# A change to a kernel

A Trainium2 kernel in raw Bass. Each change is traced through the code before it is run; then its result is given, and at the end why.

## The inputs

From the reference program:

~~~python
D_MODEL = 1024
BATCH = 1
SEQ = 256
DEPTH = 2
GRID_W = 64
CTX_LEN = 256
N_MIXERS = 2
RET_HEADS = 4
RET_QK_DIM = D_MODEL // RET_HEADS
RET_V_DIM = 2 * D_MODEL // RET_HEADS
RET_CHUNK = 128
NAT_HEAD_DIM = 32
NAT_HEADS = D_MODEL // NAT_HEAD_DIM
NAT_WIN_ROWS = 8
NAT_WIN_COLS = 16
MLP_HIDDEN = 4 * D_MODEL
ROPE_BASE = 10000.0
LN_EPS = 1e-5
DN_ALPHA = (2.0 * DEPTH) ** 0.25
DN_BETA = (8.0 * DEPTH) ** -0.25
N_RET_LAYERS = (DEPTH + 1) // 2
N_NAT_LAYERS = DEPTH // 2
PLE_DIM = 256
D_FF = 2752
M_HEADS = 4
M_HEAD_DIM = 256
M_WIDTH = M_HEADS * M_HEAD_DIM
M_CHUNK = 64
CONV_K = 4
A_Q_HEADS = 16
A_KV_HEADS = 4
A_HEAD_DIM = 64
A_GROUP = A_Q_HEADS // A_KV_HEADS
A_WIDTH = A_Q_HEADS * A_HEAD_DIM
A_KV_WIDTH = A_KV_HEADS * A_HEAD_DIM
WINDOW = 128
A_BLOCK = 128
EPS = 1e-6
N_IN = 4 * M_WIDTH + 2 * M_HEADS + A_WIDTH + 2 * A_KV_WIDTH + 2 * D_MODEL
_drawn_inputs = setup_inputs
def setup_inputs(seed=0):
    out = dict(first_inputs(seed))
    for name, value in second_inputs(seed + 1).items():
        if name != "x":
            out[name + "_2"] = value
    return out
def setup_inputs(seed=0):
    import zlib
    import numpy as np
    out = dict(_drawn_inputs(seed))
    spreads = {}
    factors = {'ada_b': 3.061,
     'nat_rpb': 8.0,
     'ffn1_norm_2': 3.969,
     'mix_norm_2': 3.4,
     'm_conv_b_2': 52.312,
     'm_igate_b_2': 200.0,
     'm_out_norm_2': 5.407,
     'a_q_norm_2': 8.0,
     'a_k_norm_2': 8.0,
     'a_sinks_2': 39.318,
     'ffn2_norm_2': 4.056,
     'ple_norm_2': 36.355}
    for name, (base, spread) in spreads.items():
        noise = np.random.default_rng([zlib.crc32(name.encode()), seed]).standard_normal(out[name].shape)
        drawn = base * np.exp(spread * noise) if base else spread * noise
        out[name] = jnp.asarray(drawn.astype(out[name].dtype))
    for name, factor in factors.items():
        out[name] = (out[name] * factor).astype(out[name].dtype)
    return out
~~~

## The kernel

This version passes the check below. Parts that the changes do not touch are left out, as marked.

~~~python
from contextlib import ExitStack
import numpy as np
import concourse.bass as bass
from concourse import mybir
F32 = mybir.dt.float32
F32R = mybir.dt.float32r
ALU = mybir.AluOpType
ACT = mybir.ActivationFunctionType
AX = mybir.AxisListType.X
P = 128
D = 1024
KT = D // P
# ... lines 13 to 26 left out
RET_V = 512
# ... lines 28 to 47 left out
C_ID, C_ROPE, C_WIN, C_PAIR, C_HEAD, C_ABS, C_REL, C_MF, C_MB, C_TRI = 0, 128, 264, 328, 330, 334, 718, 1102, 1486, 1870
# ... lines 49 to 76 left out
class Signal:
    def __init__(self, sem, name, unit=1):
        self.sem, self.name, self.unit = sem, name, unit
        self.sent = self.taken = 0
    def up(self):
        self.sent += self.unit
        return self.unit
# ... lines 84 to 88 left out
    def next(self, n=1):
        self.taken += n * self.unit
        return self.at(self.taken)
def build(nc, a, out):
    now = {"layer": 0}
    with ExitStack() as ctx:
# ... lines 95 to 97 left out
        def signal(name, unit=1):
            signals[name] = Signal(ctx.enter_context(nc.semaphore(name)), name, unit)
# ... lines 100 to 104 left out
        X = sb("X", [P, 4, D])
# ... lines 106 to 120 left out
        ident = cst[:, C_ID:C_ID + P]
        U = X[:, 2:4, :]
# ... lines 123 to 177 left out
        bank = {"last": [None] * 8}
        owned = {"act": 0, "dve": 0, "mod": 0, "soft": 0, "val": 0}
        freed = {"act": act_out, "dve": dve_out, "mod": mod_ready, "soft": soft_out, "val": val_out}
        def unit(key):
            return units[now["layer"], key]
        def open_unit(pe, key, owner, b=None):
            b = b if b is not None else min((k for k in range(8) if not bank["last"][k] or "full" in bank["last"][k]),
                                            key=lambda k: bank["last"][k]["full"] if bank["last"][k] else 0)
            last = bank["last"][b]
            if last:
                pe.wait_ge(freed[last["owner"]].sem, freed[last["owner"]].at(last["freed"]))
            assert (now["layer"], key) not in units, key
            bank["last"][b] = units[now["layer"], key] = {"bank": b, "owner": owner}
            return psum[:, b, :]
        def close_unit(key, ins):
            u = unit(key)
            owned[u["owner"]] += 1
            u["freed"] = owned[u["owner"]]
            ins.then_inc(psum_full.sem, psum_full.up())
            u["full"] = psum_full.sent
            u["need"], u["taken"] = len(split_blocks), len(blocks)
        def out_of(key):
            return freed[unit(key)["owner"]].sem
        def emptied(key):
            return freed[unit(key)["owner"]].at(unit(key)["freed"])
        def filled(key):
            return psum_full.at(unit(key)["full"])
        def bank_of(key):
            return psum[:, unit(key)["bank"], :]
# ... lines 207 to 231 left out
        def release(s, ins=None, key=None):
            if key is None:
                ins.then_inc(weights_used.sem, weights_used.up())
            split_blocks[s]["release"] = (weights_used, weights_used.sent) if key is None else (psum_full, unit(key)["full"])
# ... lines 236 to 256 left out
        rv, rg, rs = view(6400, 4, RET_V), view(8448, 4, RET_V), view(10496, 6, T)
# ... lines 258 to 260 left out
        n_bias = [view(10752, 4, 384), X[:, 2:4, :].rearrange("p a n -> p (a n)")[:, 0:1536].rearrange("p (h n) -> p h n", h=4)] + \
# ... lines 262 to 333 left out
        def _(pe):
# ... lines 335 to 340 left out
            def transposes(key, owner, tiles, b=None):
                o = open_unit(pe, key, owner, b)
                at = 0
                for t in tiles:
                    n, m = t.shape
                    ins = pe.transpose(o[0:m, at:at + n], t, ident[0:n, 0:n])
                    at += n
                close_unit(key, ins)
            def tokens_by_features(name, kts, col0, ncols, tts, oh, ol, owner, mkblock, split_k=None, after=None, ready=None, mid=None,
                                   each=None, chunks=None, order=None):
                split_k = split_k or [(k, min(4, kts - k)) for k in range(0, kts, 4)]
                outs = {}
                for b, (c, i) in enumerate(order or [(c, i) for c in range(ncols // BANK) for i in range(len(split_k))]):
                    k0, kn_ = split_k[i]
                    wh, wl, n = take_block(pe, mkblock(k0, kn_, col0 + (chunks[c] if chunks else c) * BANK, BANK))
                    for tt in tts:
                        if k0 == 0:
                            outs[c, tt] = open_unit(pe, (name, c, tt), owner)
                        for k in range(kn_):
                            kt = k0 + k
                            if ready and c == 0 and tt == tts[0]:
                                pe.wait_ge(out_of(ready(kt)), emptied(ready(kt)))
                            ins = mm3(outs[c, tt], oh(kt, tt), ol(kt, tt), wh[:, k, :], wl[:, k, :],
                                      kt == 0, kt == kts - 1)
                        if kt == kts - 1:
                            close_unit((name, c, tt), ins)
                        if mid and b == 0 and tt == tts[0]:
                            mid()
                        if each and tt != tts[-1]:
# ... lines 370 to 372 left out
                    else:
                        release(n, key=(name, c, tts[-1]))
# ... lines 375 to 378 left out
            def features_by_tokens(name, col0, ntiles, n_tok, owner, mkblock, base=0, after=None, ready=None):
                for g in range(ntiles // 2):
                    wh, wl, n = take_block(pe, mkblock(0, KT, col0 + g * 2 * P, 2 * P))
                    keys = [(name, base + 2 * g + j) for j in range(2)]
                    outs = {}
                    arriving = ready is not None and g == 0
                    for kt, j in [(kt, j) for kt in range(KT) for j in range(2)] if arriving else [(kt, j) for j in range(2) for kt in range(KT)]:
                        if arriving and j == 0:
                            pe.wait_ge(out_of(ready(kt)), emptied(ready(kt)))
                        if kt == 0:
                            outs[j] = open_unit(pe, keys[j], owner)
                        ins = mm3(outs[j][:, 0:n_tok], wh[:, kt, j * P:(j + 1) * P], wl[:, kt, j * P:(j + 1) * P],
                                  xh[:, kt, 0:n_tok], xl[:, kt, 0:n_tok], kt == 0, kt == KT - 1)
                        if kt == KT - 1:
                            close_unit(keys[j], ins)
                    key = keys[1]
                    release(n, key=key)
                    if after:
                        after(g)
            def modulation(layer, part, n):
                r, block = take_raw(pe, a["ada_w"][layer][2 * n * P:2 * (n + 1) * P, part * D:(part + 1) * D]
                                    .rearrange("(k p) n -> p k n", p=P))
                key = ("ada", layer, part)
                o = open_unit(pe, key, "act") if n == 0 else bank_of(key)
                for j in range(4):
                    kt = 2 * n + j // 2
                    ins = mm(o[32 * j:32 * j + 32, :], silc[:, 2 * kt:2 * kt + 32], r[:, j * BANK:(j + 1) * BANK], n == 0, n == 3)
                if n < 3:
                    ins.then_inc(weights_used.sem, weights_used.up())
                    block["release"] = (weights_used, weights_used.sent)
                else:
                    close_unit(key, ins)
                    block["release"] = (psum_full, unit(key)["full"])
            def modulation_columns(layer, part):
                rows = ("ada", layer, part)
                pe.wait_ge(out_of(rows), emptied(rows))
                transposes(("mod", layer, part), "mod", [mod_rows[layer][:, m * P:(m + 1) * P] for m in range(4)])
            def gates(layer, part, streams):
                pe.wait_ge(out_of(("mod", layer, part)), emptied(("mod", layer, part)))
                for s in range(streams):
                    for c in range(2):
                        key = ("gate", layer, part, s, c)
                        o = open_unit(pe, key, "act")
                        for j in range(4):
                            col = mod[:, layer, part, 4 * c + j, s:s + 1]
                            ins = mm(o[:, j * P:(j + 1) * P], col.to_broadcast([P, P]), ident, True, True)
                        close_unit(key, ins)
            def features_of(name, src, tts, some=None, banks=None):
                per = 4 // len(tts)
                for u in some or range(KT // per):
                    transposes((name, u), "dve", [src[:, tt, kt * P:(kt + 1) * P]
                                                  for kt in range(per * u, per * u + per) for tt in tts],
                               banks[u] if banks else None)
                return lambda kt: (name, kt // per)
            def vectors(i):
                now["layer"] = i + 1
                pe.wait_ge(lay_in.sem, lay_in.at(16 * N_LAYER_DMAS * (i + 1)))
                transposes(("lvec",), "act", [l_rows[0:V_ROWS, :]])
            def turn_normed(name, tiles):
                per = 4 // tiles
                for tt in range(tiles):
                    pe.wait_ge(x_ready.sem, x_ready.next())
                    for u in range(KT // per):
                        o = open_unit(pe, (name, u), "dve") if tt == 0 else bank_of((name, u))
                        for j in range(per):
                            at = (j * tiles + tt) * P
                            ins = pe.transpose(o[:, at:at + P], X[:, tt, (per * u + j) * P:(per * u + j + 1) * P], ident)
                        if tt == tiles - 1:
                            close_unit((name, u), ins)
                return lambda kt: (name, kt // per)
            def mlp(layer, tts, ready):
                n_tok = len(tts) * P
                for c in range(MLP_CHUNKS):
                    last = c == MLP_CHUNKS - 1
                    in_up = {1: 0, 3: 1} if layer == 0 else {}
                    in_down = {0: 2, 1: 3} if layer == 0 else {}
                    more_up = {2: {0: 0, 2: 1}, 3: {0: 2, 2: 3}}.get(c, {}) if layer == 0 else {}
                    def in_last_down(b):
                        if layer == 0 and b in (0, 2):
                            modulation_columns(1, 4 if b == 0 else 3)
                        if layer == 1 and b == 0:
                            vectors(0)
                            now["layer"] = 0
                    features_by_tokens(("up", layer), c * D, KT, n_tok, "dve",
                                       lambda *k: wblock(a["mlp_w1"][layer], *k), base=c * KT,
                                       after=lambda b: (b in in_up and modulation(1, c, in_up[b]), b in more_up and modulation(1, 4, more_up[b])),
                                       ready=ready if c == 0 else None)
                    tokens_by_features(("down", layer, c), KT, 0, D, tts, hid(yh, n_tok), hid(yl, n_tok), "dve",
                                       lambda k0, kn_, c0, cn: wblock(a["mlp_w2"][layer], c * KT + k0, kn_, c0, cn),
                                       after=lambda b: (b in in_down and modulation(1, c, in_down[b]), last and in_last_down(b)),
                                       ready=lambda kt: (("up", layer), c * KT + kt))
                    if layer == 0 and not last:
                        modulation_columns(1, c)
            pe.wait_ge(const_in.sem, const_in.at(16))
            pe.wait_ge(rows_in.sem, rows_in.at(16 * 4))
# ... lines 474 to 487 stand in the diff
            ask_block(wb(0, KT, 0, 2 * P))
            modulation(0, 1, 3)
            modulation_columns(0, 1)
            features_of("h0", X, range(4), range(5, KT), {k: unit(u)["bank"] for k, u in
                                                         ((5, ("ada", 0, 1)), (6, ("mod", 0, 0)), (7, ("mod", 0, 1)))})
            for h in range(RET_HEADS):
                features_by_tokens(("rq", h), h * T, 2, 2 * T, "dve", wb, ready=ready if h == 0 else None)
                modulation(0, 2 + h, 0)
                features_by_tokens(("rk", h), D + h * T, 2, 2 * T, "dve", wb)
                modulation(0, 2 + h, 1)
                tokens_by_features(("rv", h), KT, 2 * D + h * RET_V, RET_V, range(4), x_op(xh), x_op(xl), "act", wb,
                                   after=lambda b: modulation(0, 2 + h, 2 + b))
                pe.wait_ge(out_of((("rk", h), 1)), emptied((("rk", h), 1)))
                pe.wait_ge(out_of((("rv", h), 0, 3)), emptied((("rv", h), 0, 3)))
                for s in range(4):
                    n = T if s < 2 else 2 * T
                    o = open_unit(pe, ("rs", h, s), "dve")
                    for d in range(2):
                        ins = mm(o[:, 0:n], rk[:, d, s * P:(s + 1) * P], rq[:, d, 0:n], d == 0, d == 1)
                    close_unit(("rs", h, s), ins)
                if h == 0:
                    pe.wait_ge(ln_rows_in.sem, ln_rows_in.at(32))
                    transposes(("ln",), "dve", [W[0:64, P:2 * P]])
                modulation_columns(0, 2 + h)
                pe.wait_ge(out_of(("rs", h, 3)), emptied(("rs", h, 3)))
                for tt in range(4):
                    o = open_unit(pe, ("ro", h, tt), "dve")
                    if tt < 2:
                        pairs = [(s, rs[:, s, tt * P:(tt + 1) * P]) for s in range(4)]
                    else:
                        pairs = [(s, rs[:, s + 2, (tt - 2) * P:(tt - 1) * P]) for s in (2, 3)]
                    for n, (s, l) in enumerate(pairs):
                        ins = mm(o, l, rv[:, s, :], n == 0, n == len(pairs) - 1)
                    close_unit(("ro", h, tt), ins)
# ... lines 522 to 537 stand in the diff
            gates(0, 5, 2)
            marks["ret"] = len(blocks) + RING - 1
            mlp(0, range(4), turn_normed("h0m", 4))
            wb = lambda *k: wblock(a["nat_w_in"][0], *k)
            ready = turn_normed("h1", 4)
            features_by_tokens("nk", D, KT, 2 * T, "act", wb, after=lambda b: modulation(1, 5, b), ready=ready)
            features_by_tokens("nq", 0, KT, T, "act", wb)
            def nat_scores(n):
                b, qt, half = nat_pair(n)
                if n < 2:
                    for j in range(2):
                        u = bank["last"][2 * n + j]
                        if u:
                            pe.wait_ge(freed[u["owner"]].sem, freed[u["owner"]].at(u["freed"]))
                        bank["last"][2 * n + j] = {"scores": n}
                else:
                    pe.wait_ge(exp_done.sem, exp_done.at(2 * (n - 2) + 2))
                if n % 4 == 0:
                    pe.wait_ge(out_of(("nq", b)), emptied(("nq", b)))
                for j in range(2):
                    r = 2 * NAT_HD * half + NAT_HD * j
                    ins = mm(psum[:, 2 * (n % 2) + j, :], nq[r:r + NAT_HD, b, qt * P:(qt + 1) * P], nk[r:r + NAT_HD, b, :], True, True)
                ins.then_inc(scores_full.sem, scores_full.up())
            def nat_transposes(n):
                for j in range(2):
                    if n == 0:
                        u = bank["last"][4 + j]
                        pe.wait_ge(freed[u["owner"]].sem, freed[u["owner"]].at(u["freed"]))
                    else:
                        pe.wait_ge((turned_dve if turned_by_dve(n - 1, j) else turned_act).sem, turned_copies(n - 1, j))
                    pe.wait_ge(exp_done.sem, exp_done.at(2 * n + j + 1))
                    for s in range(4):
                        ins = pe.transpose(psum[:, 4 + j, s * P:(s + 1) * P], prob(n, j)[:, s * P:(s + 1) * P], ident)
                    ins.then_inc(probs_turned.sem, probs_turned.up())
            def nat_values(g):
                b, qt = g // 2, g % 2
                key = ("no", b)
                if qt == 0:
                    open_unit(pe, key, "dve", 6 + b % 2)
                o = bank_of(key)
                for n in (2 * g, 2 * g + 1):
                    for j in range(2):
                        pe.wait_ge((turned_dve if turned_by_dve(n, j) else turned_act).sem, turned_copies(n, j))
                for s in range(4):
                    for h in range(4):
                        ins = mm(o[NAT_HD * h:NAT_HD * (h + 1), qt * P:(qt + 1) * P], nv[:, s, (4 * b + h) * NAT_HD:(4 * b + h + 1) * NAT_HD],
                                 n_probT[:, (2 * g + h // 2) % N_BUFS, h % 2, s * P:(s + 1) * P], s == 0, s == 3)
                ins.then_inc(values_done.sem, values_done.up())
                seen["n", g] = (values_done, values_done.sent)
                if qt == 1:
                    pe.wait_ge(inv_ready.sem, inv_ready.at(b + 1))
                    for m in range(TT):
                        ins = pe.transpose(o[:, T + m * P:T + (m + 1) * P], n_inv[:, m * P:(m + 1) * P], ident)
                    close_unit(key, ins)
            nat_scores(0)
            nat_scores(1)
            marks["nv"] = len(blocks) + RING
            modulation_columns(1, 5)
            tokens_by_features("nv", KT, 2 * D, D, range(4), x_op(xh), x_op(xl), "act", wb)
            marks["nat"] = len(blocks) + RING
            for n in range(2, N_PAIRS + 3):
                if n < N_PAIRS:
                    nat_scores(n)
                if n < N_PAIRS + 2:
                    nat_transposes(n - 2)
                if n == 4:
                    pe.wait_ge(out_of(("nv", 1, 3)), emptied(("nv", 1, 3)))
                if n >= 4 and n % 2 == 0:
                    nat_values((n - 4) // 2)
            for b in range(6):
                bank["last"][b] = None
            gates(1, 2, 1)
            tokens_by_features("ny", KT, 0, D, range(2), hid(yh, T), hid(yl, T), "dve", lambda *k: wblock(a["nat_w_o"][0], *k),
                               ready=lambda kt: ("no", kt))
            gates(1, 5, 1)
            mlp(1, range(2), turn_normed("h1m", 2))
            def turn_x(name, us, source=None, after=None):
                if after:
                    pe.wait_ge(out_of(after), emptied(after))
                source = X if source is None else source
# ... lines 618 to 626 left out
            def feed_forward(n, ready, mid=None, after=None):
                gate, up, down = (a[f"ffn{n}_w_{x}_2"] for x in ("gate", "up", "down"))
                for c in range(FF_CHUNKS):
                    cn = ff_width(c)
                    for name, w, owner in (("fg", gate, "act"), ("fu", up, "dve")):
                        outs = {}
                        for k0, kn_ in ((0, 4), (4, 4)) if cn == BANK else ((0, KT),):
                            wh, wl, s = take_block(pe, lblock(w, k0, kn_, c * BANK, cn))
                            for tt in range(TT):
                                key = (name, n, c, tt)
                                if k0 == 0:
                                    outs[tt] = open_unit(pe, key, owner)
                                for k in range(kn_):
# ... lines 640 to 642 left out
                                    ins = mm3(outs[tt][:, 0:cn], x_op(xh)(kt, tt), x_op(xl)(kt, tt), wh[:, k, :], wl[:, k, :],
                                              kt == 0, kt == KT - 1)
                                if kt == KT - 1:
                                    close_unit(key, ins)
# ... lines 647 to 678 left out
            def hybrid_layer(i):
# ... lines 680 to 694 left out
                o = open_unit(pe, ("mif",), "dve")
# ... lines 696 to 699 left out
                close_unit(("mif",), ins)
# ... lines 701 to 709 left out
                o = open_unit(pe, ("mcol",), "dve")
                for n in range(4):
                    ins = mm(o[:, MH * n:MH * (n + 1)], rowv[4 if n < 2 else 7][:, (n % 2) * P:(n % 2 + 1) * P],
                             ident[0:MH, 0:MH], True, True)
                close_unit(("mcol",), ins)
                def mscores(h):
                    o = open_unit(pe, ("mb", h), "dve")
                    close_unit(("mb", h), mm(o[:, 0:T], ident[0:MH, h:h + 1].to_broadcast([MH, P]), rowv[6], True, True))
                    pe.wait_ge(conv_done.sem, conv_done.at(8 * i + (3, 4, 7, 8)[h]))
                    o = open_unit(pe, ("ms", h), "dve")
# ... lines 720 to 723 left out
                    close_unit(("ms", h), ins)
                def mvalues(h):
# ... lines 726 to 728 left out
                    o, d = open_unit(pe, ("mn", h), "val"), open_unit(pe, ("md", h), "dve")
                    for tt in range(TT):
                        for n, lo in enumerate((0,) if tt == 0 else (P, T)):
                            s_ = m_s[:, h % 2, lo:lo + P]
                            den = mm(d[:, tt:tt + 1], s_, ones, n == 0, n == tt)
                            if n == tt == 1:
                                close_unit(("md", h), den)
                            ins = mm(o[:, tt * MHD:(tt + 1) * MHD], s_, v_tok[:, n, h * MHD:(h + 1) * MHD], n == 0, n == tt)
                    close_unit(("mn", h), ins)
# ... lines 738 to 746 left out
                ready = features_of("hmT", U, range(2))
# ... lines 748 to 760 left out
                def ascores(n):
                    qt, c0, nh = a_heads(n)
                    h0, w_ = c0 - 16 * qt, P * (qt + 1)
                    outs = [open_unit(pe, ("as", n, j), "soft") for j in range(2)]
                    mask = a_mask[:, P - qt * P:2 * P].unsqueeze(1).to_broadcast([P, nh // 2, w_])
                    for o in outs:
                        mm(o.rearrange("p (h k) -> p h k", h=nh // 2), ident_r, mask, True, False)
                    for k in range(nh // 2):
                        for j, o in enumerate(outs):
                            h = h0 + 2 * k + j
                            p0 = AHD * j
                            ins = mm(o[:, k * w_:(k + 1) * w_], qT[p0:p0 + AHD, h // 2, qt * P:(qt + 1) * P], kT[p0:p0 + AHD, h // 4, 0:w_], False, True)
                            if k == nh // 2 - 1:
                                close_unit(("as", n, j), ins)
# ... lines 775 to 783 left out
                def avalues(n):
                    (qt, g), u = a_items[n], a_unit(n)
                    key = ("ao", u)
                    o = open_unit(pe, key, "val") if n % 3 < 2 else bank_of(key)
# ... lines 788 to 794 left out
                    if a_last[u] == n:
                        close_unit(key, ins)
                        seen[now["layer"], n] = (psum_full, unit(key)["full"])
# ... lines 798 to 836 left out
                for c in range(2):
                    for tt in range(TT):
                        o = open_unit(pe, ("pp", c, tt), "act")
# ... lines 840 to 843 left out
                        close_unit(("pp", c, tt), ins)
# ... lines 845 to 854 left out
        def _(act):
# ... lines 856 to 888 left out
            def mod_row(layer, part, last=None):
                act.wait_ge(psum_full.sem, filled(("ada", layer, part)))
# ... lines 891 to 893 left out
                act_(mod_rows[layer], bank_of(("ada", layer, part))).then_inc(act_out.sem, act_out.up())
# ... lines 895 to 907 left out
            def mlp(layer, tts):
                n = len(tts) * P
# ... lines 910 to 931 left out
            act.dma_start(X[:, 0:TT, :], a["x"][0].rearrange("(t p) n -> p t n", p=P)).then_inc(x_in.sem, x_in.up())
            act.dma_start(X[:, TT:2 * TT, :], a["ctx"][0].rearrange("(t p) n -> p t n", p=P)).then_inc(x_in.sem, x_in.up())
# ... lines 934 to 943 left out
            operand_x("h0", 0, 0)
            for h in range(RET_HEADS):
# ... lines 946 to 971 left out
                for tt in range(4):
                    act.wait_ge(psum_full.sem, filled((("rg", h), 0, tt)))
                    act_(rg[:, tt, :], bank_of((("rg", h), 0, tt)), ACT.Silu).then_inc(act_out.sem, act_out.up())
                if h == 0:
                    gates(0, 2, 2)
                for ft in range(4):
                    operand(("ron", h, ft), yh[:, ft * 2 * T:(ft + 1) * 2 * T])
# ... lines 979 to 1028 left out
            def squares_of(c, final):
                for tt in range(TT):
# ... lines 1031 to 1034 left out
                    ins = act_(U[:, tt, cols], X[:, tt, cols], ACT.Square, accum_out=small[:, at:at + 1])
# ... lines 1036 to 1260 left out
        def _(dve):
            v = nc.vector
            split = {"next": 0}
            def keep_up(key, ahead=2, beyond=0):
                u = unit(key)
# ... lines 1266 to 1332 left out
            def modulation(layer, part):
                keep_up(("mod", layer, part), 0 if layer == 0 and part < 2 else 1)
                dve.wait_ge(psum_full.sem, filled(("mod", layer, part)))
                o = bank_of(("mod", layer, part)).rearrange("p (m q c r) -> p q c m r", m=4, q=2, c=2)
                row = mod[:, layer, part].rearrange("p (c m) s -> p c m s", c=2)
                c0 = 16 + 48 * layer + 8 * part
                for c in range(2):
                    bias = vt[:, c0 + 4 * c:c0 + 4 * c + 4].unsqueeze(2).to_broadcast([P, 4, 2])
                    ins = v.scalar_tensor_tensor(out=row[:, c], in0=o[:, 0, c, :, 0:2], scalar=1.0 if part in (1, 4) else 0.0,
                                                 in1=bias, op0=ALU.add, op1=ALU.add)
                ins.then_inc(dve_own.sem, dve_own.up())
                dve.wait_ge(dve_own.sem, dve_own.now())
                for c in range(2):
                    ins = v.tensor_tensor(row[:, c], o[:, 1, c, :, 0:2], row[:, c], ALU.add)
                ins.then_inc(mod_ready.sem, mod_ready.up())
            def prescale(tts):
                for tt in tts:
                    ins = v.tensor_scalar(X[:, tt, :], X[:, tt, :], ALPHA, None, ALU.mult)
                ins.then_inc(dve_own.sem, dve_own.up())
                dve.wait_ge(dve_own.sem, dve_own.now())
            def scale_row(tt, factor, then=x_scaled, table=ln_gb):
                x = X[:, tt, :]
# ... lines 1355 to 1359 left out
            def add_gated(key, tt, c, gate, ahead=2):
# ... lines 1361 to 1367 left out
                x = X[:, tt, c * BANK:(c + 1) * BANK]
                v.tensor_tensor(x, o, x, ALU.add).then_inc(dve_out.sem, dve_out.up())
            def add_and_norm(tts, key, gate, between=None):
                stats = small[:, 32:32 + 12 * len(tts)].rearrange("p (t s) -> p t s", t=len(tts))
                def normalise(tt):
                    x, mv = X[:, tt, :], small[:, 80 + 2 * tt:82 + 2 * tt]
                    dve.wait_ge(rstd_dve.sem, rstd_dve.next())
                    v.tensor_scalar(x, x, mv[:, 0:1], small[:, 92 + tt:93 + tt], ALU.subtract, ALU.mult).then_inc(x_ready.sem, x_ready.up())
                for c in range(2):
                    if c and between:
                        between()
                    for tt in tts:
# ... lines 1380 to 1382 left out
                        v.bn_stats(st[:, 6 * c:6 * c + 6], X[:, tt, c * BANK:(c + 1) * BANK]).then_inc(dve_own.sem, dve_own.up())
# ... lines 1384 to 1389 left out
                        if tt != tts[0]:
                            normalise(tt - 1)
                normalise(tts[-1])
            def mlp(layer, tts):
                n = len(tts) * P
                for c in range(MLP_CHUNKS):
                    for kt in range(KT):
                        low((("up", layer), c * KT + kt), yl[:, kt * n:(kt + 1) * n], yh[:, kt * n:(kt + 1) * n])
                        if c == 0 and kt in tts:
                            scale_row(kt, ALPHA)
                        if layer == 1 and c == 0 and kt == len(tts):
                            dve.wait_ge(x_scaled.sem, x_scaled.now())
                            v.memset(small[:, 323:324], 0.0).then_inc(tab_free.sem, tab_free.up())
                    gate = ("gate", layer, 5, len(tts) // 2 - 1, 1)
                    def between():
                        keep_up((("down", layer, c), 0, tts[-1]), 3, 1)
                        if layer == 0:
                            modulation(1, 4)
                            modulation(1, 3)
# ... lines 1409 to 1416 left out
                    if c == MLP_CHUNKS - 1:
                        add_and_norm(tts, lambda g, tt: (("down", layer, c), g, tt), gate, between)
                    else:
                        for g in range(2):
                            for tt in tts:
                                add_gated((("down", layer, c), g, tt), tt, g, gate)
                        if layer == 0:
                            modulation(1, c)
# ... lines 1425 to 1436 left out
            modulation(0, 0)
            modulation(0, 1)
            dve.wait_ge(mod_ready.sem, mod_ready.now())
            low_x2("h0", 0, 0)
            prescale(range(4))
            rows4 = lambda t: t.rearrange("p (a b) -> p a b", a=ROWS)
            for h in range(RET_HEADS):
# ... lines 1444 to 1485 left out
                modulation(0, 2 + h)
# ... lines 1487 to 1489 left out
                for tt in range(4):
                    keep_up(("ro", h, tt))
                    dve.wait_ge(psum_full.sem, filled(("ro", h, tt)))
                    o = bank_of(("ro", h, tt))
# ... lines 1494 to 1502 left out
                for tt in range(4):
                    o = bank_of(("ro", h, tt))
# ... lines 1505 to 1507 left out
                keep_up(("ron", h, 0))
                for tt in range(4):
                    dve.wait_ge(out_of((("rg", h), 0, tt)), emptied((("rg", h), 0, tt)))
                    o = bank_of(("ro", h, tt))
                    v.tensor_tensor(rg[:, tt, :], o, rg[:, tt, :], ALU.mult).then_inc(dve_out.sem, dve_out.up())
                for ft in range(4):
                    low(("ron", h, ft), yl[:, ft * 2 * T:(ft + 1) * 2 * T], yh[:, ft * 2 * T:(ft + 1) * 2 * T])
# ... lines 1515 to 1567 left out
            modulation(1, 5)
# ... lines 1569 to 1594 left out
            def add_to_x(name, factor, then, col):
                for c in range(2):
                    for tt in range(TT):
                        x = X[:, tt, c * BANK:(c + 1) * BANK]
# ... lines 1599 to 1630 left out
            def hybrid_layer(i):
# ... lines 1632 to 1735 left out
                v.tensor_copy(ident_r, ident)
# ... lines 1737 to 1869 left out
                for c in range(2):
                    for tt in range(TT):
# ... lines 1872 to 1876 left out
                        v.tensor_tensor(X[:, tt, cols], sig_g[:, tt, cols], X[:, tt, cols], ALU.add).then_inc(x_done.sem, x_done.up())
# ... lines 1878 to 1956 left out
        def _(sp):
# ... lines 1958 to 1990 left out
            for c in range(2):
                sp.wait_ge(x_done.sem, x_done.at(4 * DEPTH - 2 + 2 * c))
                cols = slice(c * BANK, (c + 1) * BANK)
                sp.dma_start(out[0].rearrange("(t p) n -> p t n", p=P)[:, :, cols], X[:, 0:TT, cols]).then_inc(out_done.sem, out_done.up())
# ... lines 1995 to 2014 left out
~~~

## The check

Each version is built for the chip and then run in the instruction-level simulator with its race detector on. The run must end, and the outputs must be finite and agree with the reference within bounds. A version can fail by a data race, a semaphore race, a deadlock, NaN or inf, wrong values, a read of memory that it has not written, or a refusal by the build. The simulator fills memory that was never written with NaN and refuses most reads of bytes that still belong to an earlier tile.

## Change 1, to the kernel above

~~~diff
--- before.py
+++ after.py
@@ -474,14 +474,16 @@
             transposes(("vec",), "dve", [W[0:112, 0:P]])
             pe.wait_ge(act_part.sem, act_part.at(1))
             pe.wait_ge(out_of(("vec",)), emptied(("vec",)))
-            for n in range(4):
+            for n in range(3):
                 modulation(0, 0, n)
-            modulation(0, 1, 0)
             pe.wait_ge(x_in.sem, x_in.at(32))
             ready = features_of("h0", X, range(4), range(2))
+            modulation(0, 0, 3)
+            modulation(0, 1, 0)
+            features_of("h0", X, range(4), range(2, 3))
             modulation(0, 1, 1)
-            features_of("h0", X, range(4), range(2, 4))
             modulation_columns(0, 0)
+            features_of("h0", X, range(4), range(3, 4))
             modulation(0, 1, 2)
             features_of("h0", X, range(4), range(4, 5))
             wb = lambda *k: wblock(a["ret_w_in"][0], *k)
@@ -522,16 +524,9 @@
                 tokens_by_features(("rg", h), KT, 4 * D + h * RET_V, RET_V, range(4), x_op(xh), x_op(xl), "act", wb)
                 if h == 0:
                     gates(0, 2, 2)
-                outs = {}
-                for tts in ((0, 1, 2), (3,)):
-                    pe.wait_ge(out_of(("ro", h, tts[-1])), emptied(("ro", h, tts[-1])))
-                    for f in range(4):
-                        if tts[0] == 0:
-                            outs[f] = open_unit(pe, ("ron", h, f), "dve")
-                        for tt in tts:
-                            ins = pe.transpose(outs[f][:, tt * P:(tt + 1) * P], rg[:, tt, f * P:(f + 1) * P], ident)
-                        if tts[-1] == 3:
-                            close_unit(("ron", h, f), ins)
+                pe.wait_ge(out_of(("ro", h, 3)), emptied(("ro", h, 3)))
+                for f in range(4):
+                    transposes(("ron", h, f), "dve", [rg[:, tt, f * P:(f + 1) * P] for tt in range(4)])
                 tokens_by_features(("ry", h), 4, 0, D, range(4), hid(yh, 2 * T), hid(yl, 2 * T), "dve",
                                    lambda k0, kn_, c0, cn: wblock(a["ret_w_o"][0], 4 * h + k0, kn_, c0, cn),
                                    ready=lambda kt: ("ron", h, kt))
~~~

### Trace

1. The diff, hunk by hunk.
 - Prologue: `modulation(0, 0, 3)` and `modulation(0, 1, 0)` move behind `features_of("h0", X, range(4), range(2))`. `("h0", 2)` and `("h0", 3)` are split around `modulation_columns(0, 0)`. This touches the PSUM bank choice, `psum_full` numbers, `x_in`, and the order of raw `ada_w` blocks.
 - Retention head loop: the two-stage transposes of `rg`, with waits on `("ro", h, 2)` and `("ro", h, 3)`, become one wait on `("ro", h, 3)` and four `transposes` calls. This touches four `("ron", h, f)` units and `rg`.

2. Are the weight blocks still taken in the order in which they are asked for? The raw blocks are (0,0) n=0,1,2,3 and then (0,1) n=0,1,2,3, before and after. `features_of` takes no block. `ask_block(wb(...))` stays between `("h0", 4)` and `modulation(0, 1, 3)`. The order is unchanged, so this closes.

3. Is X read before it is loaded? `pe.wait_ge(x_in.sem, x_in.at(32))` still stands before the first `features_of`. Both X loads increment `x_in`, and 32 is both of them in full. This closes.

4. The accumulation of `("ada", 0, 0)` now has transposes in the middle of it. Could a transpose clear its bits? The Trainium skill's PSUM page says that the first matmul of a group clears bits over its own 2 KiB bank only. `open_unit` picks only banks that are None or have `"full"` in the unit, and `("ada", 0, 0)` has no `full` until n=3, so no h0 unit can get its bank. This closes.

5. Bank choice, old code. `open_unit` takes the minimum of `full` over the eligible banks, where None counts as 0 and ties go to the lowest index.
 - vec: bank 0, full 1.
 - ada00: bank 1, full 2.
 - ada01: bank 2, open.
 - h0 0 and 1: banks 3 and 4, full 3 and 4.
 - h0 2 and 3: banks 5 and 6, full 5 and 6.
 - mod00: bank 7, full 7.
 - h0 4: minimum is vec, bank 0, full 8.
 - ada01 closes at full 9.
 - mod01: candidates are bank 0 at 8, bank 1 at 2, bank 2 at 9, bank 3 at 3 and above. The minimum is bank 1, whose last unit is ada00 with owner `act`. Its release was already awaited by `modulation_columns(0, 0)`.

6. Bank choice, new code.
 - vec: bank 0, full 1.
 - ada00: bank 1, open during n=0..2.
 - h0 0 and h0 1: banks 2 and 3, full 2 and 3.
 - `modulation(0, 0, 3)` closes ada00 at full 4.
 - `modulation(0, 1, 0)` opens ada01 in bank 4.
 - h0 2: bank 5, full 5.
 - `modulation_columns(0, 0)`: mod00 in bank 6, full 6.
 - h0 3: bank 7, full 7.
 - h0 4: no bank is None, and the minimum is vec in bank 0. It becomes full 8.
 - `modulation(0, 1, 3)` closes ada01 at full 9.
 - `modulation_columns(0, 1)` opens mod01. The fulls are bank 0: 8, bank 1: 4, bank 2: 2, bank 3: 3, bank 4: 9, bank 5: 5, bank 6: 6, bank 7: 7. The minimum is bank 2, whose last unit is `("h0", 0)`.

7. What must PE await there? `pe.wait_ge(freed[last["owner"]].sem, freed[last["owner"]].at(last["freed"]))`. `("h0", 0)` has owner `"dve"` from `features_of`. `owned["dve"]` was 1 after vec and 2 after h0 0. So PE waits for the second `dve_out` release before the transposes of mod01.

8. Can DVE give that release earlier? The printed DVE order is `modulation(0, 0)`, `modulation(0, 1)`, `dve.wait_ge(mod_ready.sem, mod_ready.now())`, `low_x2("h0", 0, 0)`. `modulation(0, 1)` contains `dve.wait_ge(psum_full.sem, filled(("mod", 0, 1)))`. That value is 10, and it is sent only by the close of mod01. h0 0 is consumed by `low_x2`, which stands behind this wait on the same engine. The Trainium skill's PSUM page gives the VectorE queue as strict FIFO, so `low_x2` cannot pass it. The bodies of `low_x2` and the lines before `modulation(0, 0)` are left out, but the only dve unit preceding h0 0 is vec, which accounts for release 1. The modulated operand also needs scale and shift, which supports a release after `modulation(0, 1)`.

9. Could ACT break the cycle? `operand_x("h0", 0, 0)` runs on ACT, but the owner of the h0 units is `dve`, so `freed` names `dve_out`. An ACT step does not raise that counter for h0 0. The cycle stands: PE waits for DVE's release of h0 0, and DVE waits for PE's mod01.

10. Second hunk: is the missing wait on `("ro", h, 2)` needed? Both units belong to `dve_out`, and the release of `("ro", h, 3)` is the later count, made by the same loop of `v.tensor_tensor(rg[:, tt, :], ...)` with increments in order. Waiting for tt=3 therefore covers tt=0..2. Each `transposes` call writes columns 0, 128, 256 and 384 of a bank, the same layout as before, and closes once. Four units are opened in the order f=0..3, as before. This part changes timing only.

11. The explicit banks for h0 5, 6 and 7 would be 4, 6 and 2, but PE never gets there. Bank 2 would then have to hold mod01 after h0 0.

12. Weighing: the only fault is the reassignment of mod01 from the bank of ada00 to the bank of `("h0", 0)`. It depends on no timing, since banks are chosen while the code is built. The forecast is a hang in the prologue, with PE at the open of `("mod", 0, 1)` and DVE inside `modulation(0, 1)`.

Verdict before the run: it deadlocks (chance of passing: 4 in 100).

### Result

The version deadlocked.

~~~text
DeadlockException: Deadlock detected!
simulate(): machine quiescent with 45 timeline(s) still parked — deadlock:
  core 0 I-126: parked on SemWait { wait: SyncWait { sync_type: semaphore, id: 104, ant_name: Some("dve_out"), wait_mode: sem_ge_imm, wait_value: Some(2), wait_reg: None }, receive_overhead_ns: 29 }
  core 0 I-14594: parked on SemWait { wait: SyncWait { sync_type: semaphore, id: 113, ant_name: Some("mod_ready"), wait_mode: sem_ge_imm, wait_value: Some(2), wait_reg: None }, receive_overhead_ns: 4 }
  core
~~~

## Trying a fix

Steps 7 to 9 found it. I-126 awaits `dve_out` 2, the release of `("h0", 0)`; I-14594 awaits `mod_ready` 2, due after mod01. The message is cut before any `psum_full` line. The repair must return mod01 to ada00's bank, already released by ACT.

~~~diff
--- before.py
+++ after.py
@@ -410,8 +410,8 @@
                     close_unit(key, ins)
                     block["release"] = (psum_full, unit(key)["full"])
-            def modulation_columns(layer, part):
+            def modulation_columns(layer, part, b=None):
                 rows = ("ada", layer, part)
                 pe.wait_ge(out_of(rows), emptied(rows))
-                transposes(("mod", layer, part), "mod", [mod_rows[layer][:, m * P:(m + 1) * P] for m in range(4)])
+                transposes(("mod", layer, part), "mod", [mod_rows[layer][:, m * P:(m + 1) * P] for m in range(4)], b)
             def gates(layer, part, streams):
                 pe.wait_ge(out_of(("mod", layer, part)), emptied(("mod", layer, part)))
@@ -490,5 +490,5 @@
             ask_block(wb(0, KT, 0, 2 * P))
             modulation(0, 1, 3)
-            modulation_columns(0, 1)
+            modulation_columns(0, 1, unit(("ada", 0, 0))["bank"])
             features_of("h0", X, range(4), range(5, KT), {k: unit(u)["bank"] for k, u in
                                                          ((5, ("ada", 0, 1)), (6, ("mod", 0, 0)), (7, ("mod", 0, 1)))})
~~~

mod01 now opens bank 1 and waits only for ACT's release of ada00, which mod00 already needed. The units h0 5, 6 and 7 take banks 4, 6 and 1, and later units reuse the h0 banks in the passing kernel's order. The other calls keep `b=None`. The raw-block order and `ask_block` are unchanged. The remaining risk is a left-out line that counts on the old `psum_full` numbers, or a fault in the `ron` hunk that the hang hid. Chance of passing: 91 in 100.

The patched version passed the check.

The run confirms that the cycle is gone; the patched version was not run on a chip. The patch cures the fault and gives up no hunk. "Must return mod01 to ada00's bank" is too strong: bank 6, after `mod_ready` 1, would also break this cycle, if h0 7, which the explicit banks put in mod01's bank, were then moved to bank 1, since h0 6 uses bank 6 later. "Waits only for ACT's release of ada00" omits the wait for `("ada", 0, 1)`. The `ron` hunk was not tested alone.

## Why change 1 failed

`open_unit` fixes banks while the kernel is built, by the lowest `"full"`, and makes PE wait for the previous owner. That rule comes from the code. A bank is safe only if its release does not stand behind the unit being opened. Before the change, the early close of `("ada", 0, 0)` made its bank the lowest. The waits are real semaphore waits, so a chip would hang too (not run).

The trace in hindsight. The forecast was right, by the true cause. Steps 6 to 8 decided it, and their banks and counts recount correctly. Step 8 rested on the left-out body of `low_x2` for the release of `("h0", 0)`, and step 9 on the left-out part of ACT; the deadlock settles that the second release did not come. Step 10's finding on the head loop is supported by the patched version, which keeps that edit and passed.

To carry over. When a change moves the open or the close of a PSUM unit in a kernel that picks banks by lowest `"full"`, replay the choice for every later unit and check that the release it waits for does not stand behind a wait for the unit being opened, or for anything else that PE sends only later.
